# A change to a kernel

A Trainium2 kernel in Tile. Each change is traced through the code before it is run; then its result is given, and at the end why.

## The inputs

From the reference program:

~~~python
D_MODEL = 1024
BATCH = 1
SEQ = 256
DEPTH = 1
N_META = 16
DN_HEADS = 4
DN_HEAD_DIM = 128
DN_WIDTH = DN_HEADS * DN_HEAD_DIM
DN_CONV = 4
DN_CHUNK = 64
SB_HEADS = 8
SB_HEAD_DIM = 64
SB_WIDTH = SB_HEADS * SB_HEAD_DIM
SB_BLOCK = 128
N_BRANCH = 2
IN_COLS = 4 * DN_WIDTH + 2 * DN_HEADS + 3 * SB_WIDTH + N_BRANCH * D_MODEL
SPLIT_POINTS = [3 * DN_WIDTH, 4 * DN_WIDTH, 4 * DN_WIDTH + DN_HEADS, 4 * DN_WIDTH + 2 * DN_HEADS,
                4 * DN_WIDTH + 2 * DN_HEADS + 3 * SB_WIDTH]
COL_DN_V0 = 2 * DN_WIDTH
COL_SB_V0 = 4 * DN_WIDTH + 2 * DN_HEADS + 2 * SB_WIDTH
N_GROUPS = 4
EXPERTS_PER_GROUP = 8
TOP_K_IN_GROUP = 2
EXPERT_FF = 256
DEEPNORM_ALPHA = (2.0 * DEPTH) ** 0.25
DEEPNORM_BETA = (8.0 * DEPTH) ** -0.25
LN_EPS = 1e-5
RMS_EPS = 1e-6
kernel_name = "hybrid_gdn_stickbreak_hiermoe_block"
~~~

The reference program's inputs, by name, type and shape:

~~~text
x: float32 [1, 256, 1024]
meta_tokens: float32 [16, 1024]
ln_emb_g: float32 [1024]
ln_emb_b: float32 [1024]
w_in: float32 [1, 1024, 5640]
b_gate: float32 [1, 2, 1024]
dn_conv_w: float32 [1, 4, 1536]
dn_a_log: float32 [1, 4]
dn_dt_bias: float32 [1, 4]
dn_norm_g: float32 [1, 128]
w_branch_dn: float32 [1, 512, 1024]
w_branch_sb: float32 [1, 512, 1024]
w_out: float32 [1, 1024, 1024]
ln1_g: float32 [1, 1024]
ln1_b: float32 [1, 1024]
router_group_w: float32 [1, 1024, 4]
router_group_b: float32 [1, 4]
router_expert_w: float32 [1, 4, 1024, 8]
router_expert_b: float32 [1, 4, 8]
expert_w_gate: float32 [1, 4, 8, 1024, 256]
expert_w_up: float32 [1, 4, 8, 1024, 256]
expert_w_down: float32 [1, 4, 8, 256, 1024]
ln2_g: float32 [1, 1024]
ln2_b: float32 [1, 1024]
~~~

## The kernel

This version passes the check below. Parts that the changes do not touch are left out, as marked.

~~~python
# ... lines 1 to 4 stand in the diff
from concourse import mybir
from concourse._compat import with_exitstack
F32 = mybir.dt.float32
F32R = mybir.dt.float32r
BF16 = mybir.dt.bfloat16
I32 = mybir.dt.int32
U32 = mybir.dt.uint32
AF = mybir.ActivationFunctionType
# ... lines 13 to 15 left out
P = 128
D = 1024
KT = 8
NM = 16
NT = 256
L = NM + NT
HD = 4
HS = 8
NG = 4
EG = 8
NE = NG * EG
# ... lines 27 to 72 stand in the diff
NEG = -1.0e30
def f32(ap):
    return ap.bitcast(F32)
def bc(ap, shape):
    return ap.broadcast_to(shape)
def weave(fill, *chains):
    done = [0.0] * len(chains)
    live = [True] * len(chains)
    for _ in fill:
        for i, (g, n) in enumerate(chains):
            done[i] += n
            while live[i] and done[i] >= 1.0:
                done[i] -= 1.0
                live[i] = next(g, "end") != "end"
def drain(g):
    for _ in g:
        pass
@with_exitstack
def block_kernel(ctx: ExitStack, tc: tile.TileContext, io, out, dbg=None):
    nc = tc.nc
    V, A, G, T, S = nc.vector, nc.scalar, nc.gpsimd, nc.tensor, nc.sync
    ctx.enter_context(tc.manual_schedule(engines={mybir.EngineType.Pool}))
    A.preload_act_table_set("silu_and_others")
    const = ctx.enter_context(tc.tile_pool(name="const", bufs=1))
    psp_cm = tc.tile_pool(name="psp", bufs=1, space=PSUM)
    psp = psp_cm.__enter__()
    PB = {"acc": 2, "gd": 3, "sb": 3}
    def ps(tag, name):
        return psp.tile([P, 512], F32, tag=tag, bufs=PB[tag], name=name)
    def v4(t):
# ... lines 103 to 108 stand in the diff
    ht = ht_cm.__enter__()
    pools = {"hx": ctx.enter_context(tc.tile_pool(name="hx", bufs=1, side="right", reuse_waits="tile"))}
# ... lines 111 to 117 stand in the diff
    S.dma_start(xm, io["meta_tokens"])
    S.dma_start(xt[0], io["x"][:P, :])
    A.dma_start(rows[0:8, :], io["ln_emb_g"].rearrange("(r p) -> r p", p=P))
    S.dma_start(xt[1], io["x"][P:, :])
    A.dma_start(rows[8:16, :], io["ln_emb_b"].rearrange("(r p) -> r p", p=P))
    A.dma_start(rows[16:64, :], io["dn_conv_w"].rearrange("j (r p) -> (j r) p", p=P))
    A.dma_start(rows[64:80, :], io["b_gate"].rearrange("j (r p) -> (j r) p", p=P))
    A.dma_start(rows[80:81, :], io["dn_norm_g"].rearrange("(r p) -> r p", p=P))
# ... lines 126 to 135 left out
    ident = const.tile([P, P], F32, name="ident")
    G.memset(ident, 0.0)
    G.affine_select(ident, ident, pattern=[[-1, P]], compare_op=ALU.not_equal, fill=1.0, base=0, channel_multiplier=1)
    one1 = const.tile([P, 1], F32, name="one1")
    V.memset(one1, 1.0)
    half = ht.tile([P, HD], F32, name="half")
    V.memset(half, 0.5)
# ... lines 143 to 146 left out
    G.affine_select(le, le, pattern=[[1, P]], compare_op=ALU.is_ge, fill=0.0, base=0, channel_multiplier=-1)
    gt = ht.tile([P, P], F32, name="gt")
    G.memset(gt, 1.0)
    G.affine_select(gt, gt, pattern=[[-1, P]], compare_op=ALU.is_gt, fill=0.0, base=0, channel_multiplier=1)
# ... lines 151 to 154 left out
        G.affine_select(t, t, pattern=[[-b, n // b], [0, b]], compare_op=ALU.is_ge, fill=0.0, base=0, channel_multiplier=1)
        G.affine_select(t, t, pattern=[[b, n // b], [0, b]], compare_op=ALU.is_ge, fill=0.0, base=b - 1, channel_multiplier=-1)
# ... lines 157 to 185 left out
    T.transpose(ptr[:, :NROW], rows[:NROW, :], ident[:NROW, :NROW])
    cols = ht.tile([P, NROW], F32, name="cols")
    A.copy(cols, ptr[:, :NROW])
# ... lines 189 to 193 left out
    hTh = ht.tile([P, KT, L], F32R, name="hTh")
    hTl = ht.tile([P, KT, L], F32R, name="hTl")
    for k in range(KT):
        pt = ps("gd" if k % 2 else "sb", f"pt{k}")
        for xa, n, c0 in ((xt[0], P, NM), (xm, NM, 0), (xt[1], P, NM + P)):
            T.transpose(pt[:, c0:c0 + n], xa[:n, k * P:(k + 1) * P], ident[:n, :n])
        hf = x0.tile([P, L], F32, name=f"hf{k}", tag="hf", bufs=3)
        if k % 4:
            A.activation(hf, pt[:, :L], AF.Identity, bias=bcol(k), scale=gcol(k))
            V.tensor_copy(hTh[:, k, :], hf)
        else:
            V.tensor_scalar(hf, pt[:, :L], gcol(k), bcol(k), op0=ALU.mult, op1=ALU.add)
            A.copy(hTh[:, k, :], hf)
        V.tensor_sub(hTl[:, k, :], hf, f32(hTh[:, k, :]))
    x0_cm.__exit__(None, None, None)
    gs_cm = tc.tile_pool(name="gs", bufs=1, reuse_waits="tile")
    mx = gs_cm.__enter__()
    wring = []
# ... lines 212 to 220 stand in the diff
        return wh, wl
    def mm3(pt, lh, ll, rh, rl, first, last):
        T.matmul(pt, lh, rh, start=first, stop=False)
        T.matmul(pt, lh, rl, start=False, stop=False)
        T.matmul(pt, ll, rh, start=False, stop=last)
    w_in = io["w_in"].rearrange("(k p) c -> p k c", p=P)
    todo, split = [], []
    def columns(c0, n, n0, use):
        todo.extend((c0 + j * P, n0, use, j) for j in range(n // P))
    def project(n):
        for _ in range(n):
            i = project.i
            while len(split) < min(i + WB, len(todo)):
                c = todo[len(split)][0]
                split.append(load_split(w_in[:, :, c:c + P], f"in{c}", sub=V if len(split) in DVE_SUB else G))
            c, n0, use, j = todo[i]
            wh, wl = split[i]
            pt = ps("sb" if i % 2 and i < 16 else "acc", f"pj{c}")
            for k in range(KT):
                mm3(pt[:, n0:L], wh[:, k, :], wl[:, k, :], hTh[:, k, n0:], hTl[:, k, n0:], k == 0, k == KT - 1)
            use(pt, j)
            project.i += 1
            yield
# ... lines 244 to 247 left out
    idb = const.tile([P, P], BF16, name="idb")
# ... lines 249 to 255 left out
        G.affine_select(hsel, hsel, pattern=[[-16, HD]], compare_op=ALU.is_ge, fill=0.0, base=0, channel_multiplier=1)
        G.affine_select(hsel, hsel, pattern=[[16, HD]], compare_op=ALU.is_ge, fill=0.0, base=15, channel_multiplier=-1)
# ... lines 258 to 263 left out
        G.tensor_scalar(negu, gt, NEG, None, op0=ALU.mult)
# ... lines 265 to 275 left out
        G.affine_select(n2, n2, pattern=[[-1, P]], compare_op=ALU.not_equal, fill=1.0, base=0, channel_multiplier=1)
# ... lines 277 to 293 left out
    odT = [br.tile([P, HD, NT], F32R, name=f"od{n}") for n in "hl"]
# ... lines 295 to 300 left out
    osT = [br.tile([P, 4, NT], F32R, name=f"os{n}") for n in "hl"]
# ... lines 302 to 309 left out
    def sv_use(pt, j):
# ... lines 311 to 315 left out
        cs = slice(j * P, (j + 1) * P)
# ... lines 317 to 393 left out
        V.scalar_tensor_tensor(poly, poly, 1.0, zz, op0=ALU.add, op1=ALU.mult)
        V.tensor_scalar_mul(poly, poly, 2.0)
        V.scalar_tensor_tensor(poly, aa, 0.0, poly, op0=ALU.max, op1=ALU.add)
# ... lines 397 to 405 left out
    def invert(n, nh, mtf, name, box):
        bufs = 1 if n == 64 else 2
# ... lines 408 to 423 left out
        while b <= top:
# ... lines 425 to 430 left out
            py = pst(f"y{b}")
# ... lines 432 to 456 left out
    def meta(box):
# ... lines 458 to 467 left out
        sm = mx.tile([64, 1], F32, name="sm")
# ... lines 469 to 474 left out
        V.tensor_scalar(coef4, hsel, coefm, None, op0=ALU.mult)
# ... lines 476 to 558 left out
        V.tensor_scalar(rq, rq, RMS_EPS, float(P), op0=ALU.add, op1=ALU.mult)
        G.tensor_tensor(rq, rq, mhalf, op=ALU.pow)
# ... lines 561 to 613 left out
        G.tensor_tensor(sso, sso, mhalf, op=ALU.pow)
# ... lines 615 to 621 left out
        of = mx.tile([P, HD, P], F32, name=f"of{c}", tag="gtmp", bufs=2)
# ... lines 623 to 628 left out
    def both(a, b):
        live = [a, b]
# ... lines 631 to 643 left out
    def stick_breaking():
        for j in range(4):
            po = ps("sb", f"po{j}")
            for e in range(2):
# ... lines 648 to 662 left out
                two = lambda t, o: t[:, o:o + 2 * N0].rearrange("p (c n) -> p c n", c=2)[:, :, :NM]
# ... lines 664 to 686 left out
    def parameter_rows():
        for _ in range(8):
# ... lines 689 to 697 left out
        for i, nm in enumerate(("ln1_g", "ln1_b", "ln2_g", "ln2_b", "ln_emb_g", "ln_emb_b")):
            for r in (0, 32):
                S.dma_start(lnr[r + 4 * i:r + 4 * i + 4, :], io[nm].rearrange("(n c) -> n c", n=4))
        V.tensor_scalar(lnr, lnr, asc, None, op0=ALU.mult)
        A.copy(sel, self_)
        A.copy(RB[:24], lnr[:24])
        A.copy(lnh[32:], lnr[32:])
        V.tensor_sub(RB[32:], lnr[32:], f32(lnh[32:]))
    def row(pt, i, n, start, stop):
        for q in range(2):
            c = 4 * i + 2 * n + q
            T.matmul(pt[:, q * NT:(q + 1) * NT], bc(sel[:, c:c + 1], [56, P]), RB, start=start, stop=stop)
    dn = delta_net()
    sbr = stick_breaking()
    next(dn)
    weave(project(8), (mk, 1.5), (dn, 0.8))
    weave(project(8), (dn, 0.8))
    v_there.append(True)
    weave(project(4), (dn, 1.0))
    wr = glp.tile([P, 512], F32, name="wr", tag="gl", bufs=1)[:, :KT * (NG + NE)].rearrange("p (k c) -> p k c", k=KT)
    S.dma_start(wr[:, :, :NG], io["router_group_w"].rearrange("(k p) c -> p k c", p=P))
    for g in range(NG):
        S.dma_start(wr[:, :, NG + g * EG:NG + (g + 1) * EG], io["router_expert_w"][g].rearrange("(k p) e -> p k e", p=P))
    weave(project(20), (dn, 1.0), (sbr, 1.0), (parameter_rows(), 1.0))
    drain(dn)
    drain(sbr)
    gs_cm.__exit__(None, None, None)
    ht_cm.__exit__(None, None, None)
# ... lines 726 to 762 stand in the diff
    mgT = [tl.tile([P, KT, NT], F32R, name=f"mg{n}") for n in "hl"]
    stream, ahead = [], []
    for f in range(0, KT, 2):
        for nm in ("w_branch_dn", "w_branch_sb"):
            stream.append((io[nm][:, f * P:(f + 2) * P].rearrange("(k p) c -> p k c", p=P), f"{nm}{f}"))
    for n in range(2):
        for k in range(0, KT, 2):
            stream.append((io["w_out"][k * P:(k + 2) * P, n * 512:(n + 1) * 512].rearrange("(k p) c -> p k c", p=P), f"o{n}{k}"))
    def weights(i):
        while len(ahead) < min(i + WB, 13):
            src, name = stream[len(ahead)]
            ahead.append(load_split(src, name, sub=G if len(ahead) in POOL_SUB else V))
        return ahead[i]
    ln1r = tl.tile([2 * KT, P], F32, name="ln1r")
    S.dma_start(ln1r[:KT, :], io["ln1_g"].rearrange("(r p) -> r p", p=P))
    S.dma_start(ln1r[KT:, :], io["ln1_b"].rearrange("(r p) -> r p", p=P))
# ... lines 779 to 783 left out
    def router():
        S.dma_start(bias[:, :NG], io["router_group_b"].partition_broadcast(P))
        S.dma_start(bias[:, NG:], io["router_expert_b"].partition_broadcast(P))
        S.dma_start(g1, io["ln1_g"].rearrange("(p k) -> p k", k=KT))
        S.dma_start(b1, io["ln1_b"].rearrange("(p k) -> p k", k=KT))
# ... lines 789 to 796 left out
        T.matmul(pws, bc(one1, [P, P]), wrk, start=True, stop=True)
# ... lines 798 to 808 left out
    for f in range(0, KT, 2):
        ws = [(weights(f), odT), (weights(f + 1), osT)]
        for j in range(2):
            cs = slice(j * P, (j + 1) * P)
# ... lines 813 to 830 left out
    xn_cm = tc.tile_pool(name="xn", bufs=1, reuse_waits="tile")
    xn = ctx.enter_context(xn_cm)
    wo_cm = tc.tile_pool(name="wo", bufs=1, reuse_waits="tile")
    wo = wo_cm.__enter__()
    h1 = xt
    lg = keep.tile([P, 2, NG + NE], F32, name="lg")
    hv = [h1[t].rearrange("p (q k) -> p k q", k=KT) for t in range(2)]
    st1 = [keep.tile([P, 2, 6], F32, name=f"st1{i}") for i in range(2)]
    xnh, xnl = [], []
    spill = nc.dram_tensor("spill", (NT, D), F32).ap()
    def logits_half(t, n):
        pt = ps("sb", f"h1T{t}{n}")
        for k in range(4):
            T.transpose(pt[:, k * P:(k + 1) * P], h1[t][:, (4 * n + k) * P:(4 * n + k + 1) * P], ident)
        h1T = tl.tile([P, 4, P], F32, name=f"h1T{t}{n}", tag="gb", bufs=2)
        for i, cp in enumerate((V.tensor_copy, A.copy)):
            cp(h1T[:, 2 * i:2 * i + 2, :], pt[:, i * NT:(i + 1) * NT].rearrange("p (k t) -> p k t", k=2))
        plg = plgs[t]
        for k in range(4):
            T.matmul(plg, h1T[:, k, :], wr[:, 4 * n + k, :], start=n + k == 0, stop=n == 1 and k == 3)
    def scale_residual(t):
        G.tensor_tensor(h1[t], h1[t], g1s, op=ALU.mult)
    def logits(t, pool):
# ... lines 854 to 860 stand in the diff
        V.tensor_mul(nmr, nmu, r)
        V.scalar_tensor_tensor(lg[:, t], wsum, nmu, plgs[t], op0=ALU.mult, op1=ALU.add)
        V.scalar_tensor_tensor(lg[:, t], lg[:, t], r, bias, op0=ALU.mult, op1=ALU.add)
# ... lines 864 to 870 stand in the diff
    desc = keep.tile([P, EG], F32, name="desc")
    G.iota(desc, [[-1, EG]], base=EG, channel_multiplier=0, allow_small_or_imprecise_dtypes=True)
    gm, dm = (keep.tile([P, 2, 1], F32, name=f"r_{n}") for n in ("gm", "dm"))
    AA = keep.tile([P, 2, 2, NE], F32, name="AA")
    asb = keep.tile([P, 2, NE], BF16, name="asb")
    def route(t):
        def s_(name, n=NG * EG):
            return keep.tile([P, n], F32, name=f"{name}{t}", tag=f"r{name}", bufs=1)
        gl, el = lg[:, t, :NG], lg[:, t, NG:].rearrange("p (g e) -> p g e", g=NG)
        v3 = lambda x: x.rearrange("p (g e) -> p g e", g=NG)
        d3 = bc(desc[:, None, :], [P, NG, EG])
        x3 = lambda m: bc(m[:, :, None], [P, NG, EG])
        V.tensor_reduce(gm[:, t, :], gl, axis=AX.X, op=ALU.max)
        a, b, og = s_("ga", NG), s_("gb", 1), s_("go", NG)
        V.scalar_tensor_tensor(a, gl, gm[:, t, :], desc[:, :NG], op0=ALU.is_equal, op1=ALU.mult)
        V.tensor_reduce(b, a, axis=AX.X, op=ALU.max)
        V.tensor_scalar(og, a, b, None, op0=ALU.is_equal)
        x, ms = el, []
        for i in range(2):
            m, a, b, o = s_(f"m{i}", NG), s_("a"), s_("b", NG), s_("o")
            V.tensor_reduce(m, x, axis=AX.X, op=ALU.max)
            V.tensor_tensor(v3(a), x, x3(m), op=ALU.is_equal)
            V.tensor_tensor(v3(a), v3(a), d3, op=ALU.mult)
            V.tensor_reduce(b, v3(a), axis=AX.X, op=ALU.max)
            V.tensor_tensor(v3(o), v3(a), x3(b), op=ALU.is_equal)
            V.tensor_tensor(v3(AA[:, i, t, :]), v3(o), x3(og), op=ALU.mult)
            ms.append(m)
            if i == 0:
                x = v3(s_("x"))
                V.scalar_tensor_tensor(x, v3(o), NEG, el, op0=ALU.mult, op1=ALU.add)
        V.tensor_add(asb[:, t, :], AA[:, 0, t, :], AA[:, 1, t, :])
# ... lines 902 to 931 stand in the diff
                row(pt, 0, i, True, True)
                A.copy(g1s[:, i * 512:(i + 1) * 512], pt)
        steps = [(t, i) for t in range(2) for i in range(4)] if n else [(t, i) for i in range(4) for t in range(2)]
        for t, i in steps:
            wh, wl = ws[i] if n else weights(8 + i)
            ts_ = slice(t * P, (t + 1) * P)
            for k in range(2):
                kk = 2 * i + k
                mm3(pts[t], mgT[0][:, kk, ts_], mgT[1][:, kk, ts_], wh[:, k, :], wl[:, k, :], kk == 0, kk == KT - 1)
            if i == 3:
                V.scalar_tensor_tensor(h1[t][:, ns], h1[t][:, ns], ALPHA, pts[t], op0=ALU.mult, op1=ALU.add)
                V.bn_stats(st1[t][:, n, :], h1[t][:, ns])
                if n == 0:
                    logits_half(t, 0)
                elif t == 0:
                    logits(t, xn)
    wo_cm.__exit__(None, None, None)
    mo = ctx.enter_context(tc.tile_pool(name="mo", bufs=1, reuse_waits="tile"))
    rt_cm = tc.tile_pool(name="rt", bufs=1, reuse_waits="tile")
    rt = rt_cm.__enter__()
    oneb = rt.tile([P, P], BF16, name="oneb")
    G.memset(oneb, 1.0)
    offs = rt.tile([P, 1 + NE], F32, name="offs")
# ... lines 955 to 969 stand in the diff
    G.iota(smod[CAP:], [[0, 1]], base=0, channel_multiplier=1, allow_small_or_imprecise_dtypes=True)
    gl = lg[:, :, :NG]
    def warm_up(src, n, name):
        pwm = pm("g", name)
        for _ in range(n):
            T.matmul(pwm[:src.shape[1], :P], src, ident, start=True, stop=True)
    warm_up(lg.rearrange("p t c -> p (t c)"), NW1, "pwm1")
    def r2(name, n=1):
        return rt.tile([P, 2, n], F32, name=name)
    pr = pm("y", "pr")
# ... lines 980 to 984 left out
    rkc = rt.tile([P, 3, NE], F32, name="rkc")
    V.tensor_scalar_min(rkc[:, 2, :], pr[:, 2 * NE:3 * NE], float(CAP))
# ... lines 987 to 989 left out
    cnt = rt.tile([1, NE], F32, name="cnt")
    A.copy(cnt, pr[:1, 2 * NE:3 * NE])
    V.tensor_tensor_scan(offs[:, 1:], bc(one1, [P, NE]), rkc[:, 2, :], 1.0, op0=ALU.mult, op1=ALU.add)
    pos = rt.tile([P, 2, NE], F32, name="pos")
    V.tensor_add(pos, rk, bc(offs[:, None, :NE], [P, 2, NE]))
    V.scalar_tensor_tensor(pos, rk, float(CAP), pos, op0=ALU.is_lt, op1=ALU.mult)
    q2, psel = rt.tile([P, 2, 2, NE], F32, name="q2"), rt.tile([P, 2, 2], F32, name="psel")
    V.tensor_mul(q2, AA, bc(pos[:, None, :, :], [P, 2, 2, NE]))
    V.tensor_reduce(psel, q2, axis=AX.X, op=ALU.add)
    xp = ctx.enter_context(tc.tile_pool(name="xp", bufs=1, side="right", reuse_waits="tile"))
    XS = xp.tile([P, KT, NSLOT + CAP], F32, name="XS")
    XA = f32(lt.tile([P, 1024], F32R, name="XA", tag="wr2").rearrange("p (k s) -> p k s", k=KT))
    S2 = lt.tile([P, 1024], F32R, name="S2", tag="wr1").rearrange("p (t s) -> p t s", t=2)
    S1 = [S2[:, t, :] for t in range(2)]
    px = {}
    def gather(c, k, tag):
        pt = px[c, k] = pm(tag, f"px{c}{k}").rearrange("p (k s) -> p k s", k=2)
        for i in range(2):
            for t in range(2):
                s_ = S1[t][:, c * NT:(c + 1) * NT]
                T.matmul(pt[:, i, :], xnh[t][:, k + i, :], s_, start=t == 0, stop=False)
                T.matmul(pt[:, i, :], xnl[t][:, k + i, :], s_, start=False, stop=t == 1)
    def affine(dst, src, k, eng):
        if eng is A:
            A.activation(dst, src, AF.Identity, bias=b1[:, k:k + 1], scale=g1[:, k:k + 1])
        else:
            eng.tensor_scalar(dst, src, g1[:, k:k + 1], b1[:, k:k + 1], op0=ALU.mult, op1=ALU.add)
    for c in range(2):
        cs_ = slice(c * NT, (c + 1) * NT)
        for t in range(2):
            s_ = S1[t][:, cs_]
            V.tensor_scalar(s_, iot[:, cs_], psel[:, 0, t:t + 1], None, op0=ALU.is_equal)
            V.scalar_tensor_tensor(s_, iot[:, cs_], psel[:, 1, t:t + 1], f32(s_), op0=ALU.is_equal, op1=ALU.add)
        for k in range(0, KT, 2):
            gather(c, k, ("g", "g", "t", "y")[k // 2] if c else f"y{k // 4}{k // 2 % 2}")
            if c == 0:
                for i in range(2):
                    affine(XA[:, k + i, :], px[c, k][:, i, :2 * CAP], k + i, A if i else V)
# ... lines 1028 to 1046 stand in the diff
    cmax = rt.tile([1, 1], F32, name="cmax")
    V.tensor_reduce(cmax, cnt, axis=AX.X, op=ALU.max)
    cmi = mo.tile([1, 1], I32, name="cmi")
    V.tensor_copy(cmi, cmax)
    mrk = mo.tile([P, 2, NE], BF16, name="mrk")
    t0 = rt.tile([P, 2, NE], F32, name="mrk0")
    V.scalar_tensor_tensor(t0, rk, 1.0, asb, op0=ALU.add, op1=ALU.mult)
    V.tensor_scalar_add(mrk, t0, -1.0)
    rkT = mo.tile([NE, NT], BF16, name="rkT")
    ge, gp = r2("ge", NG), r2("gp")
    V.tensor_sub(ge, gl, bc(gm, [P, 2, NG]))
    A.activation(ge, ge, AF.Sigmoid, scale=-1.0)
    V.reciprocal(ge, ge)
    V.tensor_scalar_add(ge, ge, -1.0)
    V.tensor_reduce(gp, ge, axis=AX.X, op=ALU.add)
    V.reciprocal(gp, gp)
    CW = []
    for i in range(2):
        w_ = r2(f"w{i}")
        A.activation(w_, dm, AF.Sigmoid, scale=(1.0, -1.0)[i])
        V.tensor_mul(w_, w_, gp)
        c = mo.tile([P, 2, NE], F32, name=f"cw{i}")
        V.tensor_mul(c, AA[:, i], bc(w_, [P, 2, NE]))
        CW.append(c)
    A.activation(rt.tile([P, 2, 1], F32, name="warmed"), dm, AF.Silu)
    cov = mo.tile([P, 2, NE], F32, name="cov")
    V.tensor_add(cov, CW[0], CW[1])
    V.scalar_tensor_tensor(cov, rk, float(CAP), cov, op0=ALU.is_ge, op1=ALU.mult)
    rhs = glp.tile([P, 512], F32, name="rh", tag="gl", bufs=1).rearrange("p (i s) -> p i s", i=4)
    for i in range(2):
        q, a = rt.tile([P, 2, NE], F32, name=f"qr{i}"), r2(f"rs{i}")
        V.scalar_tensor_tensor(q, rk, 1.0, AA[:, i], op0=ALU.add, op1=ALU.mult)
        V.tensor_reduce(a, q, axis=AX.X, op=ALU.add)
        for t in range(2):
            V.tensor_scalar(rhs[:, 2 * i + t, :].rearrange("p (a s) -> p a s", a=2), bc(iot[:, None, :CAP], [P, 2, CAP]), a[:, t, :], None, op0=ALU.is_equal)
# ... lines 1082 to 1181 stand in the diff
    def overflow(t, hT, ow):
        S.dma_start(ow[:, :1024], spill[t * P:(t + 1) * P, :])
        for k4 in range(2):
            pt = pm("g", f"opt{t}{k4}")
            for k in range(4):
                T.transpose(pt[:, k * P:(k + 1) * P], ow[:, :1024].rearrange("p (q k) -> p k q", k=KT)[:, 4 * k4 + k, :], ident)
            for k in range(4):
                affine(hT[:, 4 * k4 + k, :], pt[:, k * P:(k + 1) * P], 4 * k4 + k, V)
        with tc.For_i(0, NE, 1) as e:
            one = bass.ds(e, 1)
            V.tensor_copy(occ, cov[:, t, one])
            og = pm("g", f"og{t}")
            for k2 in range(0, KT, 2):
                ogu = ow[:, :1024].rearrange("p (i k f) -> p i k f", k=2, i=2)
                for i, nm in enumerate(("expert_w_gate", "expert_w_up")):
# ... lines 1197 to 1203 stand in the diff
            pt = pm("t", f"ot{t}")
            for r in range(2):
                T.transpose(pt[:, r * P:(r + 1) * P], oh.rearrange("p (q r) -> p r q", r=2)[:, r, :], ident)
            oT = oo[:, FF:].rearrange("p (a b) -> p a b", a=2)
            A.copy(oT.rearrange("p a b -> p (a b)"), pt[:, :NT])
            for n in range(2):
                cs_ = slice(n * 512, (n + 1) * 512)
                odn = ow[:, 1024:].rearrange("p (r d) -> p r d", r=2)
                S.dma_start(odn, io["expert_w_down"][one].rearrange("o (p r) d -> p (o r) d", r=2)[:, :, cs_])
# ... lines 1213 to 1266 stand in the diff
        row(pt, i, n, True, True)
        A.copy((g2, b2)[i - 2][:, n * 512:(n + 1) * 512], pt)
    ms.__exit__(None, None, None)
# ... lines 1270 to 1273 left out
    mv2, nm2, rs2, nr2 = (const.tile([P, 2, w], F32, name=f"{n}2") for n, w in (("mv", 2), ("nm", 1), ("rs", 1), ("nr", 1)))
    for t in range(2):
        V.bn_aggr(mv2[:, t, :], st2[t])
    G.tensor_scalar(rs2, mv2[:, :, 1:2], LN_EPS, None, op0=ALU.add)
# ... lines 1278 to 1284 stand in the diff
    nmu, r, nmr = norm[1]
    V.tensor_mul(nmr, nmu, r)
    A.activation(o, y[t][n], AF.Identity, bias=nmr, scale=r)
# ... lines 1288 to 1290 left out
    for o, ns, t, n in (quarter(0, 0), quarter(0, 1), quarter(1, 0)):
        V.scalar_tensor_tensor(o, y[t][n], norm[t][0], g2[:, ns], op0=ALU.add, op1=ALU.mult)
        V.scalar_tensor_tensor(o, o, norm[t][1], b2[:, ns], op0=ALU.mult, op1=ALU.add)
        S.dma_start(out[t * P:(t + 1) * P, ns], o)
_SHAPES = {
    "x": (NT, D), "meta_tokens": (NM, D), "ln_emb_g": (D,), "ln_emb_b": (D,), "w_in": (D, 5640), "b_gate": (2, D),
    "dn_conv_w": (4, 1536), "dn_a_log": (HD,), "dn_dt_bias": (HD,), "dn_norm_g": (P,), "w_branch_dn": (512, D),
    "w_branch_sb": (512, D), "w_out": (D, D), "ln1_g": (D,), "ln1_b": (D,), "router_group_w": (D, NG),
    "router_group_b": (NG,), "router_expert_w": (NG, D, EG), "router_expert_b": (NE,),
    "expert_w_gate": (NE, D, FF), "expert_w_up": (NE, D, FF), "expert_w_down": (NE, FF, D), "ln2_g": (D,), "ln2_b": (D,),
}
def kernel(**inputs):
    import numpy as np
    import concourse.bacc as bacc
    from concourse.bass_utils import run_bass_kernel_spmd
    nc = bacc.Bacc("TRN2", target_bir_lowering=False, num_devices=1, dynamic_dma_scratch_size=1024)
    arrays, io = {}, {}
    for name, shape in _SHAPES.items():
        a = np.ascontiguousarray(np.asarray(inputs[name]).reshape(shape))
        arrays[name] = a
        io[name] = nc.dram_tensor(name, shape, mybir.dt.from_np(a.dtype), kind="ExternalInput").ap()
# ... lines 1312 to 1316 left out
~~~

## The check

Each version is built for the chip and then run in the instruction-level simulator with its race detector on. The run must end, and the outputs must be finite and agree with the reference within bounds. A version can fail by a data race, a semaphore race, a deadlock, NaN or inf, wrong values, a read of memory that it has not written, or a refusal by the build. The simulator fills memory that was never written with NaN and refuses most reads of bytes that still belong to an earlier tile. Tile gives a tile its slot at its first write; tiles of one tag take their slots in the order in which the code first writes them, while other ready work may be reordered; a deadlock over slots is found when the kernel is built.

## Change 1, to the kernel above

~~~diff
--- before.py
+++ after.py
@@ -1,4 +1,3 @@
-import itertools
 from contextlib import ExitStack
 import concourse.bass as bass
 import concourse.tile as tile
@@ -27,46 +26,17 @@
 FF = 256
 CAP = 64
 NSLOT = 2 * NT
-EXU = 11
-EXE = 2
-EXL = 2
-EXD = 2
-ND = 2
-HXU = 20
+GU_EX, DN_EX = 4, 3
+GU_EE, GU_MP = 2, 1
 WB = 3
 WR = 3
 DVE_SUB = (6, 8, 10)
-OVJ = 15
 NW1 = 10
 POOL_SUB = (1, 3)
 POOL_ADD = ()
 RT_AT = 2
 XR_AT = (0, 6)
 NW2 = 12
-SEQ = [(k, int(s), *(e or [""])) for k, s, *e in (w.split(":") for w in (
-    "L5:-1 sc:1 ch00:-1 ch01:-1 cl13:0:D gl0:0 cl00:-1:D ch02:-1 G13:0 cl01:-1:P gs0:0 dl10:1:D yh0:1 R2:0 gl1:0 G00:-1 L0:-3 yl0:1 ch03:-1 "
-    "xh1:-1 G01:-1 R3:-31 sA0:1 cl02:-1:D ch10:-1 D10:1 gs1:0 si:0 ch11:-1 D11:1 cl03:-1:D xl1:-1 L1:-3 G02:-1 R1:-50 L2:-3 sB0:1 ch12:-1 "
-    "cl10:-1:D dh00:0 cl11:-1:D L3:-3 sr:0 G03:-1 xh0:-2 sm:0 G10:-1 yh1:1 cl12:-1:D tu:0 dl00:0:D yl1:1 ph:0 G11:-1 G12:-1 sA1:1 sB1:1 pl:0 "
-    "D00:0 L4:-2 dh10:0 ch13:-1 xl0:-2 R0:-1 D01:0 "
-).split())]
-PLACE = {k: float(p) for k, p in (w.split(":") for w in (
-    "D10.0:1.2720 G00.0:-2.5096 G01.0:-1.6996 G02.0:-1.6796 G03.0:-1.5096 G10.0:-0.7696 G11.0:-0.7292 G12.0:-0.6292 G13.0:-0.5992 "
-    "L0.0:-8.7196 L1.0:-7.7596 R1.0:-0.7896 R2.0:-0.8396 R3.0:-0.5896 ch00.0:-5.7296 ch01.0:-6.7596 ch02.0:-4.3896 ch03.0:-5.8696 "
-    "ch10.0:-2.4696 ch11.0:-1.3896 ch12.0:-0.8296 ch13.0:-0.7296 cl00.0:-4.7696 cl01.0:-6.7496 cl02.0:-1.8696 cl03.0:-1.7296 cl10.0:-1.5092 "
-    "cl11.0:-0.8696 cl12.0:-0.7688 cl13.0:-0.5996 gl0.0:-0.7692 gs0.0:-0.6796 gs1.0:0.1404 sA0.0:1.2716 sc.0:1.2304 sm.0:0.2704 "
-    "xh0.0:-7.5196 xh1.0:-1.5296 xl0.0:-3.8696 xl1.0:-0.8996 yl0.0:1.2704 ch00.1:-0.5796 ch01.1:-0.5696 ch02.1:-0.4896 ch10.1:0.2708 "
-    "cl00.1:-0.4796 cl02.1:0.0104 cl03.1:0.2404 dl00.1:1.5304 gs1.1:1.2708 si.1:1.2904 xh0.1:-0.6296 ch12.2:1.4004 cl02.2:1.2712 "
-    "D11.13:14.3504 G01.13:12.2708 G02.13:12.2712 G03.13:12.3004 G12.13:12.5604 ch01.13:12.1104 ch03.13:12.2404 cl01.13:12.1704 "
-    "cl10.13:12.2704 cl12.13:12.5204 dh10.13:13.5204 dl10.13:13.5704 yh1.13:14.4104 D00.14:15.1212 D01.14:15.1304 D10.14:15.5204 "
-    "D11.14:16.0604 G00.14:13.1204 G01.14:13.1304 G02.14:13.1312 G03.14:13.2704 cl02.14:13.1308 cl03.14:13.2104 dh00.14:15.1204 "
-    "dh10.14:15.1704 dl00.14:15.1208 dl10.14:15.2908 gl0.14:13.3404 gs1.14:14.2104 pl.14:14.6204 sA0.14:15.4308 sA1.14:16.2712 "
-    "sB0.14:16.2404 sB1.14:16.3304 tu.14:14.4504 yh0.14:15.3004 yh1.14:16.2504 yl0.14:15.4204 yl1.14:16.2804 D00.15:16.4904 D01.15:16.5404 "
-    "D10.15:17.5208 D11.15:17.5304 G00.15:14.2412 G01.15:14.3004 G02.15:14.4204 G12.15:15.0104 G13.15:15.2904 ch02.15:14.2108 "
-    "ch03.15:14.2404 ch10.15:14.2804 ch11.15:14.3104 ch12.15:14.4604 ch13.15:15.2004 cl12.15:14.6104 cl13.15:15.2104 gl1.15:15.3304 "
-    "gs0.15:15.2804 gs1.15:15.4208 ph.15:16.2808 pl.15:16.4604 sA0.15:17.5204 sA1.15:24.2804 sB0.15:19.3304 sB1.15:32.5304 sc.15:16.5004 "
-    "si.15:15.4304 sr.15:16.2704 tu.15:16.2708 xh0.15:13.2804 xh1.15:14.2304 xl0.15:13.4704 xl1.15:14.2408 yh0.15:17.1404 yh1.15:20.2104 "
-    "yl0.15:17.3604 yl1.15:20.2108 "
-).split())}
 LN_EPS = 1e-5
 RMS_EPS = 1e-6
 ALPHA = 2.0 ** 0.25
@@ -103,6 +73,7 @@
         return t.rearrange("p (h t) -> p h t", h=HD)
     late_cm = tc.tile_pool(name="late", bufs=1)
     lt = ctx.enter_context(late_cm)
+    rg = ctx.enter_context(tc.tile_pool(name="rg", bufs=1, reuse_waits="tile"))
     br_cm = tc.tile_pool(name="br", bufs=1)
     br = br_cm.__enter__()
     ht_cm = tc.tile_pool(name="ht", bufs=1)
@@ -111,7 +82,7 @@
     glp = ctx.enter_context(tc.tile_pool(name="glp", bufs=1, side="right", reuse_waits="tile"))
     x0_cm = tc.tile_pool(name="x0", bufs=1)
     x0 = x0_cm.__enter__()
-    hx = pools["hx"].tile([P, 2048], F32, name="h1", tag="ru", bufs=1).rearrange("p (t d) -> p t d", t=2)
+    hx = pools["hx"].tile([P, 2048], F32, name="h1", tag="rd", bufs=1).rearrange("p (t d) -> p t d", t=2)
     xt = [hx[:, t, :] for t in range(2)]
     xm = x0.tile([NM, D], F32, name="xm")
     rows = x0.tile([P, P], F32, name="rows")
@@ -212,9 +183,9 @@
     def load_split(src, name, pool=None, bufs=WB, sub=None):
         a, b = src.shape[1:]
         wring.append(name)
-        raw, wh, wl = (
-            pl_.tile([P, 1024], dt, name=f"{n}_{name}", tag=t_, bufs=bf).rearrange("p (a b) -> p a b", a=a)
-            for n, t_, dt, pl_, bf in (("wr", f"wr{len(wring) % WR}", F32, lt, 1), ("wh", "wh", F32R, pool or lt, bufs), ("wl", "wl", F32R, pool or lt, bufs)))
+        raw = lt.tile([P, 1024], F32, name=f"wr_{name}", tag=f"wr{len(wring) % WR}").rearrange("p (a b) -> p a b", a=a)
+        both = (pool or rg).tile([P, 2048], F32R, name=f"ws_{name}", tag="rd", bufs=bufs)
+        wh, wl = (both[:, i * 1024:(i + 1) * 1024].rearrange("p (a b) -> p a b", a=a) for i in range(2))
         S.dma_start(raw, src)
         A.copy(wh, raw)
         (sub or V).tensor_sub(wl, raw, f32(wh))
@@ -726,37 +697,26 @@
     ex_cm = tc.tile_pool(name="ex", bufs=1, side="right", reuse_waits="tile")
     ex = ctx.enter_context(ex_cm)
     raw = {}
-    units = []
-    order = ["ex"] * EXU + ["ee"] * EXE
-    ring = order[:EXD] + ["mp"] * EXL + order[EXD:]
-    while len(order) < HXU:
-        order.append(ring[0])
-        ring = ring[1:] + ring[:1]
-    ring = ["hx"] + ring
-    pools["ex"] = ex
-    def unit(name):
-        i = len(units)
-        units.append(name)
-        k = order[i] if i < len(order) else ring[(i - len(order)) % len(ring)]
-        return pools[k].tile([P, 2048], F32, name=name, tag="ru", bufs=ring.count(k))
-    def load_all():
-        for j in range(NE // 2 + 1):
-            for e in range(2 * j, min(2 * j + 2, NE)):
-                raw[e] = [[], None]
-                for c in range(2):
-                    t = unit(f"gu{e}{c}").rearrange("p (a k f) -> p a k f", a=2, k=4)
-                    for a_, nm in enumerate(("expert_w_gate", "expert_w_up")):
-                        S.dma_start(t[:, a_], io[nm][e].rearrange("(p k) f -> p k f", k=KT)[:, 4 * c:4 * c + 4, :])
-                    raw[e][0].append(t)
-                    yield
-            for e in range(max(2 * j - 2, 0), 2 * j):
-                raw[e][1] = unit(f"dn{e}").rearrange("p (r d) -> p r d", r=2)
+    pools["ex"], pools["rg"] = ex, rg
+    gu_order = ["ex"] * GU_EX + ["ee"] * GU_EE + ["mp"] * GU_MP
+    dn_order = ["ex"] * DN_EX + ["rg"] * WB + ["hx"]
+    taken = {"gu": 0, "rd": 0}
+    def unit(tag, name):
+        order = gu_order if tag == "gu" else dn_order
+        k = order[taken[tag] % len(order)]
+        taken[tag] += 1
+        return pools[k].tile([P, 4096 if tag == "gu" else 2048], F32, name=name, tag=tag, bufs=order.count(k))
+    def load_gu(*es):
+        for e in es:
+            if e < NE:
+                raw[e] = [unit("gu", f"gu{e}").rearrange("p (a k f) -> p a k f", a=2, k=KT), None]
+                for a_, nm in enumerate(("expert_w_gate", "expert_w_up")):
+                    S.dma_start(raw[e][0][:, a_], io[nm][e].rearrange("(p k) f -> p k f", k=KT))
+    def load_dn(*es):
+        for e in es:
+            if e < NE:
+                raw[e][1] = unit("rd", f"dn{e}").rearrange("p (r d) -> p r d", r=2)
                 S.dma_start(raw[e][1], io["expert_w_down"][e].rearrange("(p r) d -> p r d", r=2))
-                yield
-    loading, loaded = load_all(), []
-    def load(n):
-        while len(loaded) < min(n, 3 * NE):
-            loaded.append(next(loading))
     keep = ctx.enter_context(tc.tile_pool(name="keep", bufs=1, side="right"))
     tl_cm = tc.tile_pool(name="tl", bufs=1, side="right", reuse_waits="tile")
     tl = tl_cm.__enter__()
@@ -854,7 +814,6 @@
         logits_half(t, 1)
         mv, r = row_stats(st1[t], P, f"l1{t}")
         if t:
-            presplit(1, V)
             scale_residual(0)
         nmu, nmr = (keep.tile([P, 1], F32, name=f"{n}{t}") for n in ("nmu", "nmr"))
         V.tensor_scalar_mul(nmu, mv[:, 0:1], -1.0)
@@ -864,7 +823,7 @@
         route(t)
         A.activation(h1[t], h1[t], AF.Identity, bias=nmr, scale=r)
         for l_, n in ((xnh, "h"), (xnl, "l")):
-            l_.append(pool.tile([P, 1024], F32R, name=f"xn{n}{t}", tag="xn", bufs=2 * ND).rearrange("p (k q) -> p k q", k=KT))
+            l_.append(pool.tile([P, 1024], F32R, name=f"xn{n}{t}", tag=f"xn{t}{n}").rearrange("p (k q) -> p k q", k=KT))
         A.dma_start(spill[t * P:(t + 1) * P, :], h1[t])
         A.copy(xnh[t], hv[t])
         G.tensor_sub(xnl[t], hv[t], f32(xnh[t]))
@@ -902,30 +861,14 @@
         V.tensor_sub(ms[0], ms[0], ms[1])
         V.tensor_mul(ms[0], ms[0], og)
         V.tensor_reduce(dm[:, t, :], ms[0], axis=AX.X, op=ALU.add)
-    ready = {}
-    def part(n, q, name):
-        return (mo if q == 3 else lt).tile([P, 1024], F32R, name=name, tag=n, bufs=1 if q == 3 else WB)
-    def split_1(e, q):
-        wh, wl = (part(n, q, f"{n}{e}{q}").rearrange("p (a k f) -> p a k f", k=2, a=2) for n in ("wh", "wl"))
-        src = raw[e][0][q // 2][:, :, 2 * (q % 2):2 * (q % 2) + 2, :]
-        A.copy(wh, src)
-        ready[e, q] = wh, wl, src
-    def split_2(e, q, sub):
-        wh, wl, src = ready[e, q]
-        sub.tensor_sub(wl, src, f32(wh))
-    ahead4 = iter(range(4))
-    def presplit(n, sub=G):
-        for q in itertools.islice(ahead4, n):
-            split_1(0, q)
-            split_2(0, q, sub)
     plgs = [ps("gd", f"plg{t}")[:, :NG + NE] for t in range(2)]
     for n in range(2):
         pts = [ps("acc", f"pw{n}_{t}") for t in range(2)]
         ns = slice(n * 512, (n + 1) * 512)
         if n:
             ws = [weights(12)] + [load_split(*stream[13 + i], wo, 3, G if 13 + i in POOL_SUB else V) for i in range(3)]
-            load(EXU)
-            presplit(2)
+            load_gu(0, 1, 2, 3)
+            load_dn(0, 1, 2)
             g1s = f32(lt.tile([P, 1024], F32R, name="g1s", tag="wr0"))
             for i in range(2):
                 pt = ps("sb", f"pg1s{i}")
@@ -955,15 +898,16 @@
     G.memset(offs[:, 0:1], 1.0)
     iot = rt.tile([P, NSLOT], F32, name="iot")
     G.iota(iot, [[1, NSLOT]], base=1, channel_multiplier=0, allow_small_or_imprecise_dtypes=True)
-    logits(1, xn if ND > 1 else rt)
+    logits(1, xn)
     tl_cm.__exit__(None, None, None)
     psp_cm.__exit__(None, None, None)
     pools["ee"] = ctx.enter_context(tc.tile_pool(name="ee", bufs=1, side="right", reuse_waits="tile"))
-    load(EXU + EXE)
+    load_dn(3)
+    load_gu(4, 5)
+    load_dn(4, 5)
     psm = ctx.enter_context(tc.tile_pool(name="psm", bufs=1, space=PSUM, reuse_waits="tile"))
     def pm(tag, name):
         return psm.tile([P, 512], F32, tag=tag, bufs=2 if tag == "g" else 1, name=name)
-    presplit(1)
     scale_residual(1)
     smod = mo.tile([P, 1], F32, name="smod")
     G.iota(smod[:CAP], [[0, 1]], base=0, channel_multiplier=1, allow_small_or_imprecise_dtypes=True)
@@ -1028,19 +972,17 @@
     offi = mo.tile([1, NE], I32, name="offi")
     V.tensor_scalar_add(offi, offs[:1, :NE], -1.0)
     xsd = {}
-    def slots_1(e):
-        h = e % 2
-        hi, lo = slice(CAP * h, CAP * h + CAP), slice(CAP * (1 - h), CAP * (1 - h) + CAP)
-        off_ = nc.values_load(offi[0:1, e:e + 1], engines=(mybir.EngineType.Activation, mybir.EngineType.DVE), min_val=0, max_val=CAP if e < 2 else NSLOT) if e else 0
-        xs = lt.tile([P, 1024], F32R, name=f"xs{e}", tag=f"wr{e % 2}").rearrange("p (k s) -> p k s", k=KT)
+    def slots(e, eng):
+        j, h = e // 2, e % 2
+        if h == 0:
+            xsd[j] = f32(lt.tile([P, 1024], F32R, name=f"xs{j}", tag=f"wr{j % 2}").rearrange("p (k s) -> p k s", k=KT))
+        et = mybir.EngineType.Activation if eng is A else mybir.EngineType.DVE
+        off_ = nc.values_load(offi[0:1, e:e + 1], engines=(et,), min_val=0, max_val=CAP if e < 2 else NSLOT) if e else 0
         win = (XA if e < 2 else XS)[:, :, bass.ds(off_, CAP)] if e else XA[:, :, :CAP]
-        A.copy(xs[:, :, hi], win)
-        xsd[e] = xs, hi, lo, win
-    def slots_2(e):
-        xs, hi, lo, win = xsd[e]
-        V.tensor_sub(xs[:, :, lo], win, f32(xs[:, :, hi]))
-    slots_1(0)
-    slots_2(0)
+        dst = xsd[j][:, :, CAP * h:CAP * h + CAP]
+        (A.copy if eng is A else V.tensor_copy)(dst, win)
+    slots(0, A)
+    slots(1, V)
     for c in (1, 0):
         for k in range(KT):
             affine(XS[:, k, c * NT:(c + 1) * NT], px[c, k - k % 2][:, k % 2, :], k, A if k % 2 else V)
@@ -1082,100 +1024,64 @@
     cs = mo.tile([P, NE // 2], F32, name="cs")
     rt_cm.__exit__(None, None, None)
     mp = pools["mp"] = ctx.enter_context(tc.tile_pool(name="mp", bufs=1, reuse_waits="tile"))
-    pads = [mp.tile([P, 2, P], d, name=f"hd{i}") for i, d in enumerate((F32R, F32R, F32))]
-    gst = mp.tile([P, 512], F32, name="gs")
-    sct = [mp.tile([P, NT], F32R, name=f"sc{i}") for i in range(2)]
-    occ = mp.tile([P, 1], F32, name="occ")
-    pgd, gld, gsd, scd, hid, pyd = {}, {}, {}, {}, {}, {}
-    def gate_up(e, q):
-        xs = xsd[e][0]
-        if q == 0:
-            pgd[e] = pm("g", f"pg{e}")
-        wh, wl, _ = ready.pop((e, q))
-        for k in range(2):
-            T.matmul(pgd[e], xs[:, 2 * q + k, :], wh[:, :, k, :], start=q + k == 0, stop=False)
-            T.matmul(pgd[e], xs[:, 2 * q + k, :], wl[:, :, k, :], start=False, stop=q == 3 and k == 1)
-    def gathered_1(e):
-        _, hi, lo, _ = xsd[e]
-        gld[e] = glp.tile([P, 512], F32, name=f"gl{e}", tag="gl", bufs=1)
-        A.copy(gld[e][hi], pgd[e][lo])
-    def gathered_2(e):
-        _, hi, lo, _ = xsd.pop(e)
-        if e % 2 == 0:
-            gsd[e // 2] = gst
-        V.tensor_add(gsd[e // 2][hi], pgd.pop(e)[hi], gld.pop(e)[hi])
-    pc = []
+    load_gu(6)
+    hd = []
+    occ = mo.tile([P, 1], F32, name="occ")
+    two = lambda t: [t[:, i * NT:(i + 1) * NT] for i in range(2)]
+    sct = two(lt.tile([P, 1024], F32R, name="sc", tag="wr2"))
+    gst = two(f32(xn.tile([P, 1024], F32R, name="gs", tag="xn1l")))
+    half = lambda h: slice(CAP * h, CAP * h + CAP)
+    pgd, pyd, ptd = {}, {}, {}
+    def gate_up(j, ks):
+        if 0 in ks:
+            pgd[j] = pm("g", f"pg{j}")
+        for k in ks:
+            for h in range(2):
+                T.matmul(pgd[j][half(h), :], xsd[j][:, k, half(h)], raw[2 * j + h][0][:, :, k, :], start=k == 0, stop=k == KT - 1)
     def weigh():
         pt = pm("y", "pcs")
         for i in range(2):
             for t in range(2):
                 T.matmul(pt[:, :NE], rhs[:, 2 * i + t, :], CW[i][:, t, :], start=t + i == 0, stop=t + i == 2)
-        pc.append(pt)
+        pc2 = pt[:, :NE].rearrange("p (j h) -> p h j", h=2)
+        V.tensor_copy(cs[:CAP], pc2[:CAP, 0, :])
+        V.tensor_copy(cs[CAP:], pc2[CAP:, 1, :])
+        both = glp.tile([P, 512], F32, name="hd", tag="gl", bufs=1).rearrange("p (i r s) -> p i r s", i=2, r=2)
+        hd.extend(both[:, i] for i in range(2))
     def ranks():
         prk = pm("t", "prk")
         for t in range(2):
             T.matmul(prk[:NE, t * P:(t + 1) * P], mrk[:, t, :], idb, start=True, stop=True)
         A.copy(rkT, prk[:NE, :NT])
-    def scatter_rows(j):
-        hid[j] = pm("t", f"pt{j}")
+    def scatter_map(j):
+        ptd[j] = pm("t", f"pt{j}")
         for h in range(2):
-            T.matmul(hid[j][CAP * h:CAP * h + CAP, NT:], bc(idb[:NE, 2 * j + h:2 * j + h + 1], [NE, CAP]), rkT, start=True, stop=True)
-    def scatter_map(j):
-        scd[j] = sct[j % 2]
-        V.tensor_scalar(scd[j], hid[j][:, NT:], smod, None, op0=ALU.is_equal)
-    def activate_1(j):
-        gs_ = gsd[j]
-        A.activation(gs_[:, :FF], gs_[:, :FF], AF.Silu)
-    def activate_2(j):
-        if j == 0:
-            pc2 = pc[0][:, :NE].rearrange("p (j h) -> p h j", h=2)
-            V.tensor_copy(cs[:CAP], pc2[:CAP, 0, :])
-            V.tensor_copy(cs[CAP:], pc2[CAP:, 1, :])
-        gs_ = gsd[j]
-        V.scalar_tensor_tensor(gs_[:, :FF], gs_[:, FF:], cs[:, j:j + 1], gs_[:, :FF], op0=ALU.mult, op1=ALU.mult)
+            T.matmul(ptd[j][half(h), NT:], bc(idb[:NE, 2 * j + h:2 * j + h + 1], [NE, CAP]), rkT, start=True, stop=True)
+        V.tensor_scalar(sct[j % 2], ptd[j][:, NT:], smod, None, op0=ALU.is_equal)
+    def activate(j):
+        pg, gs = pgd.pop(j), gst[j % 2]
+        A.activation(gs, pg[:, :FF], AF.Silu)
+        V.scalar_tensor_tensor(gs, pg[:, FF:], cs[:, j:j + 1], gs, op0=ALU.mult, op1=ALU.mult)
     def turn(j):
-        hv = gsd.pop(j)[:, :FF].rearrange("p (q r) -> p r q", r=2)
+        hv = gst[j % 2].rearrange("p (q r) -> p r q", r=2)
+        pt = ptd.pop(j)
         for r in range(2):
-            T.transpose(hid[j][:, r * P:(r + 1) * P], hv[:, r, :], ident)
-    def pad_1(j):
-        hv = hid[j][:, :NT].rearrange("p (r i s) -> p i r s", r=2, i=2)
-        A.copy(pads[0][:, :, :CAP], hv[:, 0])
-        A.copy(pads[2][:, :, CAP:], hv[:, 1])
-    def pad_2(j):
-        hv = hid[j][:, :NT].rearrange("p (r i s) -> p i r s", r=2, i=2)
-        V.tensor_sub(pads[1][:, :, :CAP], hv[:, 0], f32(pads[0][:, :, :CAP]))
-    def split_down_1(j, n):
-        wh, wl = (xn.tile([P, 1024], F32R, name=f"{m}d{j}{n}", tag="xn", bufs=2 * ND).rearrange("p (r d) -> p r d", r=2) for m in ("wh", "wl"))
-        src = raw[2 * j][1][:, :, n * 512:(n + 1) * 512]
-        A.copy(wh, src)
-        ready[j, n, "d"] = wh, wl, src
-    def split_down_2(j, n, sub):
-        wh, wl, src = ready[j, n, "d"]
-        sub.tensor_sub(wl, src, f32(wh))
-    def down(j, n, i):
-        begin = (j, n) not in pyd
-        if begin:
-            pyd[j, n] = pm("y", f"py{j}{n}")
-        py, (hh, hl, hf) = pyd[j, n], pads
-        if not i:
-            wh, wl, _ = ready.pop((j, n, "d"))
+            T.transpose(pt[:, r * P:(r + 1) * P], hv[:, r, :], ident)
+        A.copy(hd[j % 2], pt[:, :NT].rearrange("p (r s) -> p r s", r=2))
+    def down(j, n, tag):
+        py = pm(tag, f"py{j}{n}")
         for r in range(2):
-            first, last = begin and r == 0, not begin and r == 1
-            if i:
-                T.matmul(py, hf[:, r, :], raw[2 * j + 1][1][:, r, n * 512:(n + 1) * 512], start=first, stop=last)
-            else:
-                mm3(py, hh[:, r, :], hl[:, r, :], wh[:, r, :], wl[:, r, :], first, last)
-    def cut_1(j, n):
-        yy = lt.tile([P, 1024], F32R, name=f"yy{j}{n}", tag="wr2").rearrange("p (a b) -> p a b", a=2)
-        py = pyd[j, n]
-        pyd[j, n] = py, yy[:, 0, :], yy[:, 1, :]
+            for h in range(2):
+                T.matmul(py[half(h), :], hd[j % 2][:, r, half(h)], raw[2 * j + h][1][:, r, n * 512:(n + 1) * 512], start=r == 0, stop=r == 1)
+        yy = xn.tile([P, 1024], F32R, name=f"yy{j}{n}", tag=("xn0h", "xn0l", "xn1h")[(2 * j + n) % 3]).rearrange("p (a b) -> p a b", a=2)
         A.copy(yy[:, 0, :], py)
-    def cut_2(j, n):
-        py, yh, yl = pyd[j, n]
-        V.tensor_sub(yl, py, f32(yh))
-    def scatter(j, n, p_):
-        for t in range(2):
-            T.matmul(y[t][n], scd[j][:, t * P:(t + 1) * P], pyd[j, n][1 + p_], start=False, stop=p_ == 1 and j == NE // 2 - 1)
+        V.tensor_sub(yy[:, 1, :], py, f32(yy[:, 0, :]))
+        pyd[j, n] = yy
+    def scatter(j, n):
+        yy = pyd.pop((j, n))
+        for p_ in range(2):
+            for t in range(2):
+                T.matmul(y[t][n], sct[j % 2][:, t * P:(t + 1) * P], yy[:, p_, :], start=False, stop=p_ == 1 and j == NE // 2 - 1)
     def residual_add(n, t):
         T.matmul(y[t][n], ident, h1[t][:, n * 512:(n + 1) * 512], start=True, stop=False)
         row(y[t][n], 1, n, False, False)
@@ -1197,7 +1103,7 @@
                     S.dma_start(ogu[:, i], io[nm][one].rearrange("o (p k) f -> p (o k) f", k=KT)[:, k2:k2 + 2, :])
                 for k in range(2):
                     T.matmul(og, hT[:, k2 + k, :], ogu[:, :, k, :], start=k2 + k == 0, stop=k2 + k == KT - 1)
-            oo = glp.tile([P, 512], F32, name=f"oh{t}", tag="gl", bufs=1)
+            oo = f32(xn.tile([P, 1024], F32R, name=f"oh{t}", tag="xn0h"))[:, :512]
             oh = oo[:, :FF]
             A.activation(oh, og[:, :FF], AF.Silu)
             V.scalar_tensor_tensor(oh, og[:, FF:], occ, oh, op0=ALU.mult, op1=ALU.mult)
@@ -1213,54 +1119,48 @@
                 for r in range(2):
                     T.matmul(y[t][n], oT[:, r, :], odn[:, r, :], start=False, stop=False)
     G.memset(XS[:, :, NSLOT:], 0.0)
-    for q in pads:
-        G.memset(q.bitcast(F32), 0.0)
     y = [[pm(f"y{t}{n}", f"y{t}{n}") for n in range(2)] for t in range(2)]
     ms = tc.manual_schedule(engines={mybir.EngineType.PE, mybir.EngineType.Activation, mybir.EngineType.DVE})
     ms.__enter__()
     NJ = NE // 2
-    ENG = {"D": V, "P": G}
-    turns = []
-    def step(k, j, eng):
-        if k[0] == "R":
+    for t in range(2):
+        for n in range(2):
+            residual_add(n, t)
+    weigh()
+    ranks()
+    for j in range(NJ + 1):
+        if j < NJ:
+            gate_up(j, range(2))
+        if j > 1:
+            scatter(j - 2, 1)
+        if j < NJ:
+            scatter_map(j)
+            gate_up(j, range(2, 4))
+        if j > 0:
+            down(j - 1, 0, "y")
+        if j + 1 < NJ:
+            slots(2 * j + 2, A)
+            slots(2 * j + 3, V)
+        if j < NJ:
+            gate_up(j, range(4, KT))
             if j == 0:
-                residual_add(int(k[1]) // 2, int(k[1]) % 2)
-            return
-        if k[0] == "L":
-            turns.append(k)
-            load(len(turns))
-            return
-        v = [int(c) for c in k if c.isdigit()]
-        f = k.rstrip("0123456789")
-        if f in ("dh", "dl"):
-            v = v[:1]
-        if f in ("ch", "cl", "xh", "xl", "G", "gl", "gs"):
-            v[0] += 2 * j
-            if v[0] == 0 and f in ("ch", "cl", "xh", "xl"):
-                return
-        else:
-            v = [j] + v
-        if f in ("cl", "dl"):
-            v.append(ENG[eng])
-        OPS[f](*v)
-    OPS = {"ch": split_1, "cl": split_2, "xh": slots_1, "xl": slots_2, "G": gate_up, "gl": gathered_1, "gs": gathered_2, "sr": scatter_rows,
-           "sc": scatter_map, "si": activate_1, "sm": activate_2, "tu": turn, "ph": pad_1, "pl": pad_2, "dh": split_down_1, "dl": split_down_2,
-           "D": down, "yh": cut_1, "yl": cut_2, "sA": lambda j, n: scatter(j, n, 0), "sB": lambda j, n: scatter(j, n, 1)}
-    plan = sorted((PLACE.get(f"{k}.{j}", j + sh + i / 100), i, j) for i, (k, sh, _) in enumerate(SEQ) for j in range(NJ))
-    for _, i, j in plan:
-        k, _, eng = SEQ[i]
-        step(k, j, eng)
-        if k == "G03" and j == 0:
-            weigh()
-        if k == "gl1" and j == 0:
-            ranks()
-        if k == "gs1" and j == NJ - 1:
+                load_dn(6)
+            load_gu(2 * j + 7, 2 * j + 8)
+            activate(j)
+        if j > 0:
+            scatter(j - 1, 0)
+            down(j - 1, 1, "y" if j < NJ else "g")
+            load_dn(2 * j + 5, 2 * j + 6)
+        if j < NJ:
+            turn(j)
+        if j == NJ - 1:
             most = nc.values_load(cmi[0:1, 0:1], min_val=0, max_val=NT)
             with tc.If(most > CAP):
-                ow = unit("ow")
+                ow = unit("rd", "ow")
                 hT = f32(lt.tile([P, 1024], F32R, name="hT", tag="wr0").rearrange("p (k s) -> p k s", k=KT))
                 for t_ in range(2):
                     overflow(t_, hT, ow)
+    scatter(NJ - 1, 1)
     g2, b2 = (f32(lt.tile([P, 1024], F32R, name=f"{n}2s", tag=t)) for n, t in (("g", "wr0"), ("b", "wr1")))
     for i, n, tag in ((2, 0, "g"), (3, 0, "g"), (2, 1, "y"), (3, 1, "t")):
         pt = pm(tag, f"ln2{i}{n}")
@@ -1278,7 +1178,7 @@
     G.tensor_tensor(rs2, rs2, mhalf[:, :2, None], op=ALU.pow)
     V.tensor_scalar_mul(nm2, mv2[:, :, 0:1], -1.0)
     norm = [(nm2[:, t, :], rs2[:, t, :], nr2[:, t, :]) for t in range(2)]
-    hx = unit("o").rearrange("p (t d) -> p t d", t=2)
+    hx = unit("rd", "o").rearrange("p (t d) -> p t d", t=2)
     def quarter(t, n):
         return hx[:, t, :][:, n * 512:(n + 1) * 512], slice(n * 512, (n + 1) * 512), t, n
     o, ns, t, n = quarter(1, 1)
~~~

### Trace

1. Hunks, in diff order.
- `itertools` and the `EXU`...`PLACE` constants go; `GU_EX, DN_EX = 4, 3` and `GU_EE, GU_MP = 2, 1` arrive.
- A new pool `rg`; the `h1` tile moves from tag `ru` to `rd`.
- `load_split` puts both halves in one 8 KiB `rd` tile.
- `unit`/`load_gu`/`load_dn` replace the `load_all` generator, with tags `gu` (16 KiB) and `rd` (8 KiB).
- `presplit` calls go; the `xn` pool gets four tags `xn0h`...`xn1l`.
- `slots` replaces `slots_1/2`, with one `xs{j}` per expert pair.
- The expert body is rewritten with F32 matmuls on unsplit weights. `sct` goes to `wr2`, `gst` to `xn1l`, `hd` to `gl`, `yy` to three xn tags.
- The overflow's `oo` moves to `xn0h`; a plain loop over j replaces `plan`; `o` becomes `unit("rd", "o")`.

2. Name check. Do printed callers of removed names remain? `presplit`, `load(`, `part`, `pads`, `ready`, `pc`, `gsd` and `scd` have all lost their printed callers. The new `half = lambda h` rebinds the `half` tile, but `drain(dn)` and `drain(sbr)` have already traced the early generators. `both` inside `load_split` and `weigh` is local, so the function `both` is intact. Lines left out could use a removed name; that cannot be seen.

3. `gu` ring. The order is ex,ex,ex,ex,ee,ee,mp, seven long, and gu e takes entry e%7. gu0-3 load at n=1, gu4,5 after `ee` opens, gu6 after `mp` opens.
- j=0: `load_gu(2 * j + 7, 2 * j + 8)` gives gu7,8 into the slots of gu0,1. `gate_up(0, range(4, KT))` stands just before.
- j=3: gu13 takes mp (after gu6), gu14 takes ex (after gu7); both were read by gate_up(3).
- j=12: gu31 replaces gu24; 32 is skipped by `if e < NE`.
Each load replaces a tile whose readers are already issued, so this ring has no cycle.

4. `rd` ring. The order is ex×3, rg×3, hx. dn0-2 go to ex, dn3-5 to rg behind the last `ws_` tiles, dn6 to hx behind h1. Is h1 still needed then? `residual_add` for all four banks precedes the loop and dn6 loads inside j=0, so h1 is finished; the overflow reads `spill`.
- j=1: dn7,8 replace dn0,1, after `down(0,0)` and `down(0,1)`.
- j=13: dn31 (31%7=3, rg) replaces dn24, read by down(12) just before.
- `ow` is index 32, rg, replacing dn25, read at iteration 13. `o` is index 33, rg, replacing dn26, read at iteration 14.
dn31 keeps its own slot until down(15). No overwriting is found, and buf counts agree: rg uses `WB`=3 both in `load_split` and by `order.count`.

5. `yy` tags: index m=2j+n, slot m%3, so m waits for m-3. At loop index J, `down(J-1,0)` needs yy of (J-3,1), scattered at J-1. `down(J-1,1)` needs (J-2,0), also scattered at J-1. The first three displace xnh[0], xnl[0], xnh[1], whose last readers are the gathers. The overflow's `oh` in `xn0h` follows m=27, that is (13,1), scattered at the top of j=15; m=30 comes after. This order works, and `hd` in `gl` is no longer touched by the overflow.

6. lt tags. xs0 takes `wr0` after g1s (last read in `scale_residual(1)`). xs1 takes `wr1` after S2's gathers. `sct` takes `wr2` after XA, last read by `slots(1, V)`. At j, `slots(2*j+2, A)` writes xs{j+1} over xs{j-1}, whose gate_up is complete in program order. hT takes `wr0` after xs14. PE, ACT and DVE follow code order here, so each producer precedes its waiter.

7. PSUM. Tags: g×2, t, y, y00..y11 make eight banks. `gate_up` opens two groups in one bank, at partitions 0:64 and 64:128, each with `start=k == 0`. Does the second start erase the first's bits? The Trainium skill's PSUM page gives the zero region as bank × quadrants written, so groups in different quadrants are independent. The same holds for `down`, interleaved r outer, h inner. `ptd[j]`: the scatter rows write columns 256:512, DVE reads them into sct, then transposes take columns 0:256; nothing accumulates there. `y` with one buffer: py(j-1,1) waits for the A.copy and V subtract of py(j-1,0), both issued earlier. The final `down(15,1,"g")` finds g free after activate.

8. Operands. `xsd` is viewed through `f32`, and raw is F32, so gate_up is F32×F32; hd and raw down F32×F32; sct and yy F32R×F32R. Half-width outputs start at partition 64, a column-tile start. Each DVE op has at most one PSUM input: `V.scalar_tensor_tensor(gs, pg[:, FF:], cs..., gs)` and `V.tensor_sub(yy[:, 1, :], py, f32(yy[:, 0, :]))`. All PSUM writes are 4-byte.

9. Values. Slots 0:64 are expert 2j and 64:128 are 2j+1, in xs, pg, hd and py alike; the old swap of halves is gone from all of them. cs rows below CAP take even experts, above take odd, matching. Row f=2q+r in `turn` matches `"(p r) d"` of the down weights; d=8p+k is unchanged. Full F32 products replace split ones, so accuracy does not fall.

10. Unwritten memory. pg, py, sct, gst, hd: all 128 partitions and all read columns are written first. The XS tail gets `G.memset(XS[:, :, NSLOT:], 0.0)` before the loop's slots. Expert 1 reads XA at an offset up to 64, ending at 128, the width. `occ` is now in mo, written in the overflow loop before use.

11. Space at the end phase. Before: mo's split quarter 8192, mp 16384+3072+2048+2048, ee 16384, total 48128. Now: ee 32768, mp 16384, total 49152. Growth 1024 bytes; lt 36 KiB became lt 12 + rg 24, wo's ring and xn are equal, ex is 88 KiB both times.
Known large pieces now: right 90112+32768+18432+8192+2048=151552; left 12288+24576+16384+16384=69632; sum 221184. Against 224 KiB less the 1024 scratch, 228352, about 7 KiB remains for const, keep and the rest of mo. Printed mo is about 1.7 KiB and printed keep about 2 KiB; const is partly left out, so the total cannot be closed. While `rt` is open, the right side grows 16 KiB and mo shrinks 8; rt's printed tiles are below 8 KiB against the former mp's 23, so that phase is no worse.

12. Weighing. No race, cycle, unwritten read or wrong index came out. The riskiest new access is the pair of groups in one bank, closed by `half(h)` falling in separate quadrants with its own `start`. The space growth of 1 KiB against partly unseen const tiles is the remaining doubt, and would show as a build refusal. The forecast is a pass.

Verdict before the run: it passes the check (chance of passing: 78 in 100).

### Result

The version passed the check. It also gave the right result on a Trainium2 chip.

## Why change 1 passed

A near version deadlocked:

~~~text
DeadlockException: Deadlock detected!
Tile oh0_5127 (needed by I-5075, BassTileConditionalBlock from kernel.py::1158) is waiting for a slot of tag 'xn1h' of pool 'xn' (bufs=1); all of that tag's slots are held by yy141_5055.
If the tiles on a line above must be live at the same time, raise bufs= for their tag or give some of them another tag.
  line 1213, in kernel: with tile.TileContext(nc) as tc:
~~~

From that version to this one:

~~~diff
--- before.py
+++ after.py
@@ -1104,5 +1104,5 @@
                 for k in range(2):
                     T.matmul(og, hT[:, k2 + k, :], ogu[:, :, k, :], start=k2 + k == 0, stop=k2 + k == KT - 1)
-            oo = f32(xn.tile([P, 1024], F32R, name=f"oh{t}", tag="xn1h"))[:, :512]
+            oo = f32(xn.tile([P, 1024], F32R, name=f"oh{t}", tag="xn0h"))[:, :512]
             oh = oo[:, :FF]
             A.activation(oh, og[:, :FF], AF.Silu)
~~~

The place where this version could most easily have broken is the overflow block's scratch tile. It left `glp`'s `gl` tag, now held by `hd`, for a single-buffer `xn` tag that the `yy` tiles also use.

The `yy` tag is `(2 * j + n) % 3`. Before the `tc.If` at j = 15, three tiles matter:
- `yy131` (27, `xn0h`) has been consumed by `scatter(13, 1)` at the top of j = 15.
- `yy140` (28, `xn0l`) has been consumed by `scatter(14, 0)`.
- `yy141` (29, `xn1h`) was written by `down(14, 1)`, and its last reader, `scatter(14, 1)`, is issued at j = 16, after the block.

The line `tag="xn0h"` therefore takes a slot whose last reader is already issued. The next `yy` tile there, `yy150` (30), comes at j = 16.

With `tag="xn1h"` the near version's message names `oh0`, needed by the conditional block, waiting on a slot held by `yy141`. The block waits for `scatter(14, 1)`, which the code places behind it. `tc.manual_schedule` covers PE, so likely nothing may move that scatter ahead.

The deciding rule is that a slot is free only after all accessors of its tile, and that an `If` is scheduled as one unit. The slot wait comes from the message, the order from the code. The near version yields no program for a chip.

The trace in hindsight. Step 5 decided it: the `oh` in `xn0h` "follows m=27, that is (13,1), scattered at the top of j=15; m=30 comes after". Recounted, 27 % 3 = 0 gives `xn0h`, and 30 belongs to `down(15, 0)` at j = 16.

Step 12 names the two groups in one bank as riskiest, while the near version's fault lay in step 5's tag choice.

Step 2 could not see callers in left-out lines, and step 11 could not total `const`; the successful build settles the space doubt and the run shows no missing name. The sum in step 11 recounts to 221184 bytes, 7168 below 228352. The chip's right result also agrees with step 7's reading of separate quadrants.

To carry over. When scratch inside a `tc.If` moves to a one-buffer tag shared with a rotating ring, work out which ring tile holds that tag at the block and check that its last reader is issued before the block.
